# A change to a kernel

A Trainium2 kernel in Tile. Each change is traced through the code before it is run; then its result is given, and at the end why.

## The inputs

From the reference program:

~~~python
D_MODEL = 1024
BATCH = 1
SEQ = 512
DEPTH = 2
EPS = 1e-6
D_FF = 4 * D_MODEL
CONV_CH = D_MODEL // 2
CONV_WIDTH = 31
ATTN_HEAD_DIM = 64
ATTN_HEADS = (D_MODEL // 2) // ATTN_HEAD_DIM
ATTN_WIDTH = ATTN_HEADS * ATTN_HEAD_DIM
MOBA_BLOCK = 256
MOBA_TOP_K = 3
MOBA_Q_CHUNK = 32
AB_IN_WIDTH = 2 * CONV_CH + 3 * ATTN_WIDTH
AB_OUT_WIDTH = CONV_CH + ATTN_WIDTH
LRU_WIDTH = D_MODEL
LRU_HEADS = 8
LRU_BLOCK = LRU_WIDTH // LRU_HEADS
LRU_CONV_WIDTH = 4
LRU_C = 8.0
N_EVEN = (DEPTH + 1) // 2
N_ODD = DEPTH // 2
CHUNK = 64
N_META = 16
ROPE_THETA = 10000.0
A_HEADS = 4
A_DK = 128
A_DV = 128
A_CONV = 4
B_HEADS = 4
B_DH = 128
IDX_HEADS = 8
IDX_DIM = 64
TOPK_MAX = 256
TOPK_DIV = 4
Q_BLOCK = 64
D_FF_2 = 2816
FFN_CONV = 3
A_WIDTH = A_HEADS * A_DV
B_WIDTH = B_HEADS * B_DH
IN_SPLITS = (A_HEADS * A_DK, A_HEADS * A_DK, A_WIDTH, A_WIDTH, A_HEADS, A_HEADS,
             B_WIDTH, B_DH, B_DH, IDX_HEADS * IDX_DIM, IDX_DIM, IDX_HEADS)
IN_COLS = sum(IN_SPLITS)
def setup_inputs(seed=0):
    out = dict(first_inputs(seed))
    for name, value in second_inputs(seed + 1).items():
        if name != "x":
            out[name + "_2"] = value
    return out
def setup_inputs(seed=0):
    import zlib
    import numpy as np
    out = dict(_drawn_inputs(seed))
    spreads = {}
    factors = {'ab_ln_g': 3.021,
     'ab_ln_b': 5.101,
     'c_b_r': 8.0,
     'c_b_i': 8.0,
     'a_out_norm_2': 5.944,
     'q_norm_2': 8.0,
     'k_norm_2': 8.0,
     'kidx_norm_2': 5.868,
     'norm_ffn_2': 2.877}
    for name, (base, spread) in spreads.items():
        noise = np.random.default_rng([zlib.crc32(name.encode()), seed]).standard_normal(out[name].shape)
        drawn = base * np.exp(spread * noise) if base else spread * noise
        out[name] = __import__('jax').numpy.asarray(drawn.astype(out[name].dtype))
    for name, factor in factors.items():
        out[name] = (out[name] * factor).astype(out[name].dtype)
    return out
~~~

## The kernel

This version passes the check below. Parts that the changes do not touch are left out, as marked.

~~~python
import math
from contextlib import ExitStack
import numpy as np
import concourse.bass as bass
import concourse.tile as tile
from concourse import mybir
F32 = mybir.dt.float32
F32R = mybir.dt.float32r
I32 = mybir.dt.int32
AF = mybir.ActivationFunctionType
ALU = mybir.AluOpType
AX = mybir.AxisListType
PSUM = bass.MemoryType.PSUM
P = 128
D = 1024
KB = D // P
S = 512
META = 16
T2 = S + META
EPS = 1e-6
NEG = -1.0e30
SQ2PI = math.sqrt(2.0 / math.pi)
class K:
    def __init__(self, ctx, tc, a):
        self.tc, self.nc, self.a = tc, tc.nc, a
        self.V, self.S, self.G, self.PE = tc.nc.vector, tc.nc.scalar, tc.nc.gpsimd, tc.nc.tensor
# ... lines 27 to 32 stand in the diff
        return f"{s}_{self.n}"
    def t(self, pool, shape, tag, dt=F32, bufs=None):
        kw = {} if bufs is None else {"bufs": bufs}
        return pool.tile(shape, dt, name=self.name(tag), tag=tag, **kw)
    def setup(self):
        nc, cp = self.nc, self.cp
        self.ident = cp.tile([P, P], F32, name="ident")
# ... lines 40 to 61 left out
    def cols(self, name, i, n):
        c, o = self.vec[name]
# ... lines 64 to 82 stand in the diff
        if T == S:
            if self.wide:
                ps = self.t(self.pp, [P, 2, 512], "mm", bufs=2)[:, 0, :]
            else:
                ps = self.t(self.pp, [P, 512], "mm", bufs=4)
            return ps, [(ps, 0, S)], ps
        ps = self.t(self.pp, [P, 2, 512], "mm", bufs=2)
        h = T2 // 2
# ... lines 91 to 112 stand in the diff
        else:
            self.S.copy(hi, x)
        (lo_engine or self.V).tensor_tensor(lo, x, hi.bitcast(F32), op=ALU.subtract)
    def norm_begin(self, T):
        self.xparts = [(self.t(self.xp, [P, T2], f"xh{k}", F32R)[:, :T],
                        self.t(self.xp, [P, T2], f"xl{k}", F32R)[:, :T]) for k in range(KB)]
# ... lines 119 to 121 left out
        hi, lo = self.xparts[kb]
        self.S.activation(hi, x, AF.Copy, scale=gain)
        self.V.scalar_tensor_tensor(lo, x, gain, hi.bitcast(F32), op0=ALU.mult, op1=ALU.subtract)
# ... lines 125 to 131 left out
        V = self.V
# ... lines 133 to 135 left out
        V.tensor_scalar(yi, xi, 1, None, op0=ALU.logical_shift_right)
        V.tensor_scalar(yi, yi, -1.0, float(0x5f3759df), op0=ALU.mult, op1=ALU.add)
        for _ in range(4):
# ... lines 139 to 147 left out
        ps = self.aux()
        for i, t0, n in self.tok_tiles(T):
# ... lines 150 to 157 left out
        dg = self.t(self.sp, [P, 4, P], "diag", bufs=1)
        self.V.tensor_tensor(dg, self.ident[:, None, :].to_broadcast([P, 4, P]),
                             r[:, :4, None].to_broadcast([P, 4, P]), op=ALU.mult)
        ps = self.aux()
        self.PE.matmul(ps, lhsT=self.ones, rhs=dg.rearrange("p a b -> p (a b)"), start=True, stop=True)
# ... lines 163 to 173 left out
        self.rT = self.rsqrt(c, list(c.shape), "rn")
        self.rbc = self.spread(self.rT, T, "rbc")
    def load_x(self, nxt):
# ... lines 177 to 179 left out
        with self.tc.tile_pool(name="xin", bufs=1) as xi:
# ... lines 181 to 190 left out
    def residual(self, nb, ps, T, half=False):
        x = self.x[nb][:, T2 - T:]
        self.V.scalar_tensor_tensor(self.v3(x, T), ps, 0.5 if half else 1.0, self.v3(x, T), op0=ALU.mult, op1=ALU.add)
    def mixer_ab(self, nxt):
# ... lines 195 to 201 stand in the diff
            self.nc.scalar.dma_start(tab, a["c_alibi"])
# ... lines 203 to 237 left out
            self.dense(w_in[:, 512:1024], self.xparts, S, ev_gate)
            qk = [self.t(mp, [P, S], f"qk{b}") for b in range(8)]
# ... lines 240 to 255 stand in the diff
                o = self.t(wk, [P, 512], "attno")
# ... lines 257 to 269 stand in the diff
                    V.reciprocal(m[:, 3:4], m[:, 2:3])
# ... lines 271 to 277 stand in the diff
                        PE.matmul(po[:, :64], lhsT=pts[:, P * j:P * j + P], rhs=vt[j][:, 64 * h:64 * h + 64],
                                  start=j == 0, stop=j == i)
                    S_.activation(o[:, 64 * h:64 * h + 64], po[:, :64], AF.Copy, scale=m[:, 3:4])
                pt = self.aux()
# ... lines 282 to 305 left out
            for b in range(4):
# ... lines 307 to 312 left out
                S_.activation(t, y, AF.Tanh)
# ... lines 314 to 346 stand in the diff
            V.tensor_tensor(r2, self.rbc, self.rbc, op=ALU.mult)
            parts = self.xparts
            for half in range(2):
                hid = [(self.t(hp, [P, S], f"hh{b}", F32R), self.t(hp, [P, S], f"hl{b}", F32R)) for b in range(16)]
# ... lines 351 to 358 left out
                def down(nb, ps):
                    t = self.t(wk, [P, S], "down")
                    V.tensor_tensor(t, ps, r2, op=ALU.mult)
# ... lines 362 to 374 stand in the diff
            wi = self.t(mp, [P, 8, P], "wi")
# ... lines 376 to 378 left out
            sp = self.softplus(mp, lam, -1.0, [P, 8])
# ... lines 380 to 417 left out
            def ev_g(b, ps):
                g = self.t(wk, [P, S], "gg")
                u = self.t(wk, [P, S], "gu")
                V.tensor_tensor(g, ps, self.rbc, op=ALU.mult)
                S_.activation(u, g, AF.Square)
                V.tensor_scalar(u, u, 0.044715 * SQ2PI, SQ2PI, op0=ALU.mult, op1=ALU.add)
                G.tensor_tensor(u, u, g, op=ALU.mult)
                S_.activation(u, u, AF.Tanh)
                V.scalar_tensor_tensor(g, u, 1.0, g, op0=ALU.add, op1=ALU.mult)
                V.scalar_tensor_tensor(g, g, 0.5, h[b], op0=ALU.mult, op1=ALU.mult)
                yp[b] = (self.t(mp, [P, S], f"wt{b}", F32R), self.t(mp, [P, S], f"yl{b}", F32R))
                self.split(g, *yp[b])
# ... lines 430 to 437 left out
        V, S_ = self.V, self.S
# ... lines 439 to 444 left out
        V.tensor_tensor(e, e, x, op=ALU.min)
        S_.activation(e, e, AF.Exp)
        V.tensor_scalar(u, e, 1.0, None, op0=ALU.add)
        S_.activation(l, u, AF.Ln)
        V.tensor_scalar(d, u, 1.0, None, op0=ALU.subtract)
        V.tensor_scalar(r, d, 0.0, None, op0=ALU.is_equal)
        V.tensor_tensor(l, l, r, op=ALU.add)
        V.tensor_tensor(d, d, r, op=ALU.add)
        V.reciprocal(d, d)
        V.tensor_tensor(l, l, d, op=ALU.mult)
        V.tensor_tensor(l, l, e, op=ALU.mult)
        V.tensor_scalar(r, x, sign, 0.0, op0=ALU.mult, op1=ALU.max)
        V.tensor_tensor(r, r, l, op=ALU.add)
        return r
    def load_meta(self):
        with self.tc.tile_pool(name="meta", bufs=1) as mp:
# ... lines 461 to 471 left out
        self.sacc1 = self.t(self.xp, [P, T2], "sacc1")[:, :S]
    def turn_block(self, kb):
        S_, V, G = self.S, self.V, self.G
        x, m = self.x[kb][:, META:], self.x[kb][:, :META]
        hi, lo = self.xparts[kb]
        gain, fin, gg = self.col("norm_mix", kb), self.col("final_norm", kb), self.gg[:, kb:kb + 1]
        S_.activation(hi[:, META:], x, AF.Copy, scale=gg)
        V.scalar_tensor_tensor(lo[:, META:], x, gg, hi[:, META:].bitcast(F32), op0=ALU.mult, op1=ALU.subtract)
# ... lines 480 to 486 stand in the diff
        if kb:
            G.tensor_tensor(self.sacc, self.sacc, sq, op=ALU.add)
            G.tensor_tensor(self.sacc1, self.sacc1, s1, op=ALU.add)
    def turn_end(self):
        V = self.V
# ... lines 492 to 494 left out
        V.tensor_tensor(q, r1, r1, op=ALU.mult)
        V.tensor_tensor(c[:, :4], c[:, :4], q, op=ALU.mult)
        V.tensor_scalar(c, c, EPS, None, op0=ALU.add)
        rT = self.rsqrt(c, [P, 5], "rn")
        V.tensor_tensor(rT[:, :4], rT[:, :4], r1, op=ALU.mult)
        self.rT = rT
        self.rbc = self.spread(rT, T2, "rbc")
        f = self.spread(r1, S, "sacc1")
        for k in range(KB):
            x = self.x[k][:, META:]
# ... lines 505 to 515 stand in the diff
        a, V, S_, G, PE, nc = self.a, self.V, self.S, self.G, self.PE, self.nc
        w_in = a["w_in_2"][l]
        H4 = range(4)
        tiles = [(4, 0, META)] + [(i, META + P * i, P) for i in range(4)]
# ... lines 520 to 526 stand in the diff
            es1 = ExitStack()
# ... lines 528 to 533 stand in the diff
                nc.scalar.dma_start(tabI[i], a["c_ropeI"][i])
                nc.scalar.dma_start(tabA[i], a["c_ropeA"][i])
            tabT = self.t(ip, [P, 2, 5, 32], "tabT")
            nc.scalar.dma_start(tabT, a["c_ropeT"])
# ... lines 538 to 546 stand in the diff
            nc.sync.dma_start(r3(raw)[:, :, 8:80], wv[:, :, 3336:3408])
            S_.copy(hi[:, :640], raw[:, :640])
            V.tensor_tensor(lo[:, :640], raw[:, :640], hi[:, :640].bitcast(F32), op=ALU.subtract)
            view, halves, ps = self.mm(T2)
            for k in range(KB):
                xh, xl = self.xparts[k]
# ... lines 553 to 612 left out
            def ev_qk(name, h, out):
                def ev(b, ps):
                    hh = h + b
                    p5 = self.aux()
                    squares(ps, 0, p5)
                    V.tensor_copy(sq5[:, hh, :4], p5[:, :4])
                    V.tensor_copy(sq5[:META, hh, 4:5], p5[:META, 4:5])
                    raw = self.t(wk, [P, 3 + T2], "ax")[:, :T2]
                    S_.activation(self.v3(raw, T2), ps, AF.Copy, scale=self.col(name, l))
                    self.rope(raw, tabA, self.rotA, out[b], wk)
                return ev
            def ev_v(b, ps):
                raw = self.t(wk, [P, 3 + T2], "ax")[:, :T2]
                S_.copy(self.v3(raw, T2), ps)
                for i, t0, n in tiles:
# ... lines 628 to 637 stand in the diff
            qsc = self.t(sm, [P, 5, 5], "qsc")
            V.tensor_tensor(qsc, f5, rT[:, None, :].to_broadcast([P, 5, 5]), op=ALU.mult)
            kbc = self.spread(qsc[:, 4, :], T2, "sacc")
            V.tensor_tensor(kT, kT, kbc, op=ALU.mult)
            qn = self.t(sm, [P, 5, 4], "qn")
# ... lines 643 to 649 stand in the diff
                for h in range(8):
# ... lines 651 to 656 left out
                    if h == 0:
                        V.tensor_scalar(sc, t[:, :W], iw[:, i, h:h + 1], None, op0=ALU.mult)
# ... lines 659 to 664 stand in the diff
            G.memset(cs5, 4.0)
            def ev_a(b, ps):
# ... lines 667 to 685 left out
            def ev_z(b, ps):
                z = self.t(wk, [P, T2], "ac")
                t = self.t(wk, [P, T2], "sqq")
# ... lines 689 to 707 stand in the diff
                    V.max(m8, src)
                    if it < 15:
                        V.match_replace(out=w, in_to_replace=m8, in_values=src, imm_value=-3.0e38)
# ... lines 711 to 770 stand in the diff
            T = lambda n: self.t(sm, T54, n)
# ... lines 772 to 810 left out
# ... lines 811 to 817 stand in the diff
                return x[:n, :4 * n].rearrange("p (h c) -> p h c", h=4)
            def h128(x, n):
                return x[:n].rearrange("p (h c) -> p h c", h=4)
            def dn_prep(i, t0, n):
                d = lambda tag, bufs=None: self.t(dp, [P, 4, P], tag, bufs=bufs)
                b4 = lambda x, m: x[:n, i, :, None].to_broadcast([n, 4, m])
# ... lines 824 to 839 stand in the diff
                for h in H4:
                    PE.matmul(hn(pg, n)[:, h, :], lhsT=self.ones[:n, :n], rhs=dg[:n, h, :n], start=True, stop=True)
                dec = d("dec")
                for h in H4:
                    V.scalar_tensor_tensor(dec[:n, h, :n], hn(pg, n)[:, h, :], gc[:n, i, h:h + 1], self.mneg[:n, :n],
                                           op0=ALU.subtract, op1=ALU.add)
                S_.activation(dec[:n, :, :n], dec[:n, :, :n], AF.Exp)
# ... lines 847 to 853 stand in the diff
                pkk = self.aux()
                for h in H4:
                    PE.matmul(hn(pkk, n)[:, h, :], lhsT=k2[h][:, t0:t0 + n], rhs=k2[h][:, t0:t0 + n], start=True, stop=True)
                mt = dec
# ... lines 858 to 863 stand in the diff
                    PE.matmul(hn(pb, n)[:, h, :], lhsT=self.ones[:n, :n], rhs=db[:n, h, :n], start=True, stop=True)
                V.tensor_tensor(mt[:n, :, :n], mt[:n, :, :n], hn(pb, n), op=ALU.mult)
                X, XT = d("X"), d("XT")
# ... lines 867 to 873 stand in the diff
                        p0 = self.aux()
                        for h in H4:
                            PE.transpose(hn(p0, n)[:, h, :], ct[:n, h, :n], self.ident[:n, :n])
                        V.tensor_tensor(X[:n, :, :n], idb, hn(p0, n), op=ALU.subtract)
                        V.tensor_tensor(XT[:n, :, :n], idb, ct[:n, :, :n], op=ALU.subtract)
                    else:
# ... lines 880 to 886 stand in the diff
                            for h in H4:
# ... lines 888 to 896 left out
                for h in H4:
                    PE.matmul(pu[:, h, :], lhsT=XT[:n, h, :n], rhs=vb[:n, h, :], start=True, stop=True)
                u = vb
                S_.copy(u[:n], pu)
                pw = self.aux()
                pw = pw[:, :4 * n].rearrange("p (h c) -> p h c", h=4)
                for h in H4:
# ... lines 904 to 916 stand in the diff
                        PE.matmul(p1[:, h, :], lhsT=wT[:, h, :n], rhs=st_[:, h, :], start=True, stop=True)
                    V.tensor_tensor(u[:n], u[:n], p1, op=ALU.subtract)
# ... lines 919 to 932 stand in the diff
                if st_ is not None:
# ... lines 934 to 937 left out
                    V.tensor_tensor(o[:n], o[:n], po, op=ALU.add)
# ... lines 939 to 945 stand in the diff
# ... lines 946 to 950 left out
# ... lines 951 to 957 stand in the diff
                    hi, lo = oparts[h]
                    S_.copy(hi[:, t0:t0 + n], t[:, h, :n])
# ... lines 960 to 965 stand in the diff
            for b in range(8):
                cs = slice(P * b, P * b + P)
                t = []
                for br, wn in enumerate(("w_branch_a_2", "w_branch_b_2")):
                    wh, wl = self.weight(a[wn][l][:, cs], 4, P)
# ... lines 971 to 973 left out
                    for k in H4:
                        xh, xl = oparts[4 * br + k]
# ... lines 976 to 979 left out
                    V.scalar_tensor_tensor(self.v3(g, T2), self.v3(g, T2), 1.0, view, op0=ALU.add, op1=ALU.mult)
# ... lines 981 to 991 stand in the diff
        w_up, w_down = a["w_up_2"][l], a["w_down_2"][l]
# ... lines 993 to 999 stand in the diff
            V.tensor_scalar(rh, self.rbc, 0.5, None, op0=ALU.mult)
            parts = self.xparts
            rbc = self.rbc
            TD = S if out is not None else T2
            for half in range(2):
                hid = [(self.t(hp, [P, T2], f"hh{b}", F32R), self.t(hp, [P, T2], f"hl{b}", F32R)) for b in range(NB)]
# ... lines 1006 to 1031 left out
                def down(nb, ps):
# ... lines 1033 to 1036 left out
                    if half:
                        if out is None:
                            nxt.block(nb)
# ... lines 1040 to 1046 stand in the diff
        def put(nb, pool):
# ... lines 1048 to 1063 left out
        self.mask0 = ld("mask0", [P, P], a["c_mask"][2])
        self.lmask = ld("lmask", [P, 7, P], a["c_mask"][3:10].rearrange("a p c -> p a c"))
        self.bgh = cp.tile([P, 32], F32, name="bgh")
# ... lines 1067 to 1069 left out
        self.k, self.name, self.l, self.T = k, name, l, T
# ... lines 1071 to 1092 left out
    rot = np.zeros((2, P, P), f4)
    for m in range(P):
        k = m + 64 if m < 64 else m - 64
        rot[0, k, m] = -1.0 if m < 64 else 1.0
        k = m + 32 if m % 64 < 32 else m - 32
        rot[1, k, m] = -1.0 if m % 64 < 32 else 1.0
# ... lines 1099 to 1110 left out
def body(tc, a, out):
    with ExitStack() as ctx:
# ... lines 1113 to 1118 stand in the diff
        with tc.tile_pool(name="ps1", bufs=1, space=PSUM) as k.pp:
# ... lines 1120 to 1138 left out
        with tc.tile_pool(name="ps2", bufs=1, space=PSUM) as k.pp:
# ... lines 1140 to 1158 left out
~~~

## The check

Each version is built for the chip and then run in the instruction-level simulator with its race detector on. The run must end, and the outputs must be finite and agree with the reference within bounds. A version can fail by a data race, a semaphore race, a deadlock, NaN or inf, wrong values, a read of memory that it has not written, or a refusal by the build. The simulator fills memory that was never written with NaN and refuses most reads of bytes that still belong to an earlier tile. Tile gives a tile its slot at its first write; tiles of one tag take their slots in the order in which the code first writes them, while other ready work may be reordered; a deadlock over slots is found when the kernel is built.

## Change 1, to the kernel above

~~~diff
--- before.py
+++ after.py
@@ -27,6 +27,8 @@
         self.cp = ctx.enter_context(tc.tile_pool(name="const", bufs=1))
         self.xp = ctx.enter_context(tc.tile_pool(name="xp", bufs=1))
         self.sp = ctx.enter_context(tc.tile_pool(name="sp", bufs=2))
+        self.wp = ctx.enter_context(tc.tile_pool(name="wp", bufs=2))
+        self.lo = tc.nc.vector
         self.n = 0
     def name(self, s):
         self.n += 1
@@ -64,19 +66,15 @@
         return c[:, o + i:o + i + n]
     def aux(self, shape=None):
         return self.t(self.pp, [P, 512] if shape is None else shape, "aux", bufs=4)
-    def weights(self, es, cols, raw=2):
-        self.n += 1
-        self.wp = es.enter_context(self.tc.tile_pool(name=f"wp{self.n}", bufs=2, reuse_waits="tile"))
-        self.wn, self.wraw = cols, raw
     def weight(self, ap, kb, cols, lo_engine=None):
-        raw = self.t(self.wp, [P, self.wn], "wraw", bufs=self.wraw)
-        hi = self.t(self.wp, [P, self.wn], "whi", F32R)
-        lo = self.t(self.wp, [P, self.wn], "wlo", F32R)
+        raw = self.t(self.wp, [P, KB * P], "wraw", bufs=3)
+        hi = self.t(self.wp, [P, KB * P], "whi", F32R)
+        lo = self.t(self.wp, [P, KB * P], "wlo", F32R)
         n = kb * cols
         self.nc.sync.dma_start(raw[:, :n].rearrange("p (k c) -> p k c", k=kb),
                                ap.rearrange("(k p) c -> p k c", p=P))
         self.S.copy(hi[:, :n], raw[:, :n])
-        (lo_engine or self.V).tensor_tensor(lo[:, :n], raw[:, :n], hi[:, :n].bitcast(F32), op=ALU.subtract)
+        (lo_engine or self.lo).tensor_tensor(lo[:, :n], raw[:, :n], hi[:, :n].bitcast(F32), op=ALU.subtract)
         r = lambda x: x[:, :n].rearrange("p (k c) -> p k c", k=kb)
         return r(hi), r(lo)
     def mm(self, T):
@@ -91,22 +89,22 @@
         return ps[:, :, :h], [(ps[:, 0, :h], 0, h), (ps[:, 1, :h], h, T2)], ps
     def v3(self, x, T):
         return x if T == S else x.rearrange("p (a t) -> p a t", a=2)
-    def dense(self, w, parts, T, evac, cols=256, lo_engine=None, first=0):
+    def dense(self, w, parts, T, evac, first=0, order=None):
         kb = len(parts)
-        n = w.shape[1]
-        for c0 in range(0, n, cols):
-            c1 = min(n, c0 + cols)
-            wh, wl = self.weight(w[:, c0:c1], kb, c1 - c0, lo_engine)
-            for b0 in range(0, c1 - c0, P):
-                m = min(P, c1 - c0 - b0)
-                view, halves, ps = self.mm(T)
-                for k in range(kb):
+        for b in range(w.shape[1] // P):
+            view, halves, ps = self.mm(T)
+            n = 0
+            for k0 in range(0, kb, KB):
+                k1 = min(kb, k0 + KB)
+                wh, wl = self.weight(w[P * k0:P * k1, P * b:P * b + P], k1 - k0, P)
+                for k in order or range(k0, k1):
                     xh, xl = parts[k]
-                    for j, (wt, xt) in enumerate(((wh, xh), (wh, xl), (wl, xh))):
+                    for wt, xt in ((wh, xh), (wh, xl), (wl, xh)):
                         for o, t0, t1 in halves:
-                            self.PE.matmul(o[:m], lhsT=wt[:, k, b0:b0 + m], rhs=xt[:, t0:t1],
-                                           start=k == 0 and j == 0, stop=k == kb - 1 and j == 2)
-                evac(first + (c0 + b0) // P, view)
+                            self.PE.matmul(o, lhsT=wt[:, k - k0, :], rhs=xt[:, t0:t1],
+                                           start=n == 0, stop=n == 3 * kb - 1)
+                        n += 1
+            evac(first + b, view)
     def split(self, x, hi, lo, lo_engine=None, hi_engine=None):
         if hi_engine is self.V:
             self.V.tensor_copy(hi, x)
@@ -195,7 +193,6 @@
         a, V, S_, G, PE = self.a, self.V, self.S, self.G, self.PE
         w_in, w_out = a["ab_w_in"][0], a["ab_w_out"][0]
         with ExitStack() as es:
-            self.weights(es, 2048)
             mp = es.enter_context(self.tc.tile_pool(name="ab", bufs=1))
             wk = es.enter_context(self.tc.tile_pool(name="abw", bufs=2))
             tab = self.t(mp, [P, 512], "tab")
@@ -240,16 +237,15 @@
             self.dense(w_in[:, 1024:2048], self.xparts, S,
                        lambda b, ps: V.tensor_tensor(qk[b], ps, self.rbc, op=ALU.mult))
             vt = [self.t(mp, [P, 512], f"vt{i}") for i in range(4)]
-            for c in range(2):
-                wh, wl = self.weight(w_in[:, 2048 + 256 * c:2304 + 256 * c], KB, 256)
+            def ev_v(b, ps):
+                t = self.t(wk, [P, S], "gate")
+                V.tensor_tensor(t, ps, self.rbc, op=ALU.mult)
+                pt = self.aux()
                 for i in range(4):
-                    ps = self.t(self.pp, [P, 512], "mm", bufs=4)
-                    for k in range(KB):
-                        xh, xl = self.xparts[k]
-                        for j, (xt, wt) in enumerate(((xh, wh), (xl, wh), (xh, wl))):
-                            PE.matmul(ps[:, :256], lhsT=xt[:, P * i:P * i + P], rhs=wt[:, k, :],
-                                      start=k == 0 and j == 0, stop=k == KB - 1 and j == 2)
-                    S_.activation(vt[i][:, 256 * c:256 * c + 256], ps[:, :256], AF.Copy, scale=self.rT[:, i:i + 1])
+                    PE.transpose(pt[:, P * i:P * i + P], t[:, P * i:P * i + P], self.ident)
+                for i in range(4):
+                    S_.copy(vt[i][:, P * b:P * b + P], pt[:, P * i:P * i + P])
+            self.dense(w_in[:, 2048:2560], self.xparts, S, ev_v)
             yp = [None] * 4 + [(self.t(mp, [P, S], f"yh{b}", F32R), self.t(mp, [P, S], f"yl{b}", F32R)) for b in range(4)]
             for i in range(4):
                 W = P * (i + 1)
@@ -257,13 +253,13 @@
                 for h in range(8):
                     r0 = 64 * (h % 2)
                     q, k = qk[h // 2], qk[4 + h // 2]
-                    ps = self.aux()
+                    ps = self.t(self.pp, [P, 512], "mm", bufs=4)
                     PE.matmul(ps[:, :W], lhsT=q[r0:r0 + 64, P * i:P * i + P], rhs=k[r0:r0 + 64, :W],
                               start=True, stop=True)
-                    s = self.t(wk, [P, 512], "attns")
+                    s = self.t(self.xp, [P, T2], f"xh{h}")[:, :512]
                     V.scalar_tensor_tensor(s[:, :W], tab[:, 512 - W:], 8.0 * 2.0 ** -(h + 1), ps[:, :W],
                                            op0=ALU.mult, op1=ALU.add)
-                    m = self.t(wk, [P, 4], "attnm")
+                    m = self.t(wk, [P, 4], "attnm", bufs=8)
                     V.tensor_reduce(m[:, 0:1], s[:, :W], axis=AX.X, op=ALU.max)
                     V.tensor_scalar(m[:, 1:2], m[:, 0:1], -0.125, None, op0=ALU.mult)
                     S_.activation(s[:, :W], s[:, :W], AF.Exp, bias=m[:, 1:2], scale=0.125, accum_out=m[:, 2:3])
@@ -271,7 +267,7 @@
                     pt = self.aux()
                     for j in range(i + 1):
                         PE.transpose(pt[:, P * j:P * j + P], s[:, P * j:P * j + P], self.ident)
-                    pts = self.t(wk, [P, 512], "attnp")
+                    pts = self.t(self.xp, [P, T2], f"xl{h}")[:, :512]
                     S_.copy(pts[:, :W], pt[:, :W])
                     po = self.aux()
                     for j in range(i + 1):
@@ -314,33 +310,16 @@
                 V.scalar_tensor_tensor(y, t, 1.0, y, op0=ALU.add, op1=ALU.mult)
                 yp[b] = (self.t(mp, [P, S], f"qk{4 + b}", F32R), self.t(mp, [P, S], f"vt{b}", F32R))
                 self.split(y, *yp[b])
-            order = [4, 5, 6, 7, 0, 1, 2, 3]
             nxt.begin()
             def ev(nb, ps):
                 self.residual(nb, ps, S)
                 nxt.block(nb)
-            self.dense_rows(w_out, [yp[i] for i in order], order, S, ev)
+            self.dense(w_out, yp, S, ev, order=[4, 5, 6, 7, 0, 1, 2, 3])
             nxt.end()
-    def dense_rows(self, w, parts, order, T, evac):
-        self.dense(w, [p for _, p in sorted(zip(order, parts))], T, evac) if order == sorted(order) else \
-            self._dense_rows(w, parts, order, T, evac)
-    def _dense_rows(self, w, parts, order, T, evac):
-        kb = len(order)
-        for c0 in range(0, w.shape[1], 256):
-            wh, wl = self.weight(w[:, c0:c0 + 256], kb, 256)
-            for b0 in (0, P):
-                view, halves, ps = self.mm(T)
-                for i, (k, (xh, xl)) in enumerate(zip(order, parts)):
-                    for j, (wt, xt) in enumerate(((wh, xh), (wh, xl), (wl, xh))):
-                        for o, t0, t1 in halves:
-                            self.PE.matmul(o, lhsT=wt[:, k, b0:b0 + P], rhs=xt[:, t0:t1],
-                                           start=i == 0 and j == 0, stop=i == kb - 1 and j == 2)
-                evac((c0 + b0) // P, view)
     def mlp1(self, l, nxt):
         a, V, S_, G = self.a, self.V, self.S, self.G
         w_up, w_down = a["w_up"][l], a["w_down"][l]
         with ExitStack() as es:
-            self.weights(es, 2048)
             hp = es.enter_context(self.tc.tile_pool(name="hid", bufs=1))
             wk = es.enter_context(self.tc.tile_pool(name="hidw", bufs=2))
             r2 = self.t(hp, [P, S], "r2")
@@ -362,13 +341,12 @@
                     V.tensor_tensor(self.x[nb][:, META:], self.x[nb][:, META:], t, op=ALU.add)
                     if half:
                         nxt.block(nb)
-                self.dense(w_down[2048 * half:2048 * half + 2048, :], hid, S, down, cols=P)
+                self.dense(w_down[2048 * half:2048 * half + 2048, :], hid, S, down)
             nxt.end()
     def mixer_c(self, nxt):
         a, V, S_, G, PE = self.a, self.V, self.S, self.G, self.PE
         w_in, w_out = a["c_w_in"][0], a["c_w_out"][0]
         with ExitStack() as es:
-            self.weights(es, 2048)
             mp = es.enter_context(self.tc.tile_pool(name="lru", bufs=1))
             wk = es.enter_context(self.tc.tile_pool(name="lruw", bufs=2))
             wr = self.t(mp, [P, 8, P], "wr")
@@ -480,7 +458,7 @@
         S_.activation(hi[:, :META], m, AF.Copy, scale=gain)
         V.scalar_tensor_tensor(lo[:, :META], m, gain, hi[:, :META].bitcast(F32), op0=ALU.mult, op1=ALU.subtract)
         sq = self.sacc if kb == 0 else self.t(self.sp, [P, T2], "sq")
-        s1 = self.sacc1 if kb == 0 else self.t(self.sp, [P, T2], "sq1", bufs=1)[:, :S]
+        s1 = self.sacc1 if kb == 0 else self.t(self.sp, [P, 4, P], "diag", bufs=1).rearrange("p a b -> p (a b)")
         S_.activation(sq[:, META:], x, AF.Square, scale=fin)
         S_.activation(sq[:, :META], m, AF.Square)
         S_.activation(s1, x, AF.Square)
@@ -505,11 +483,12 @@
             V.scalar_tensor_tensor(x, x, self.col("final_norm", k), f, op0=ALU.mult, op1=ALU.mult)
     def rope(self, raw, tab, rot, out, pool):
         h = T2 // 2
-        ps = self.t(self.pp, [P, 2, 512], "mm", bufs=2)
+        t = self.t(pool, [P, T2], "ac")
         for a in range(2):
-            self.PE.matmul(ps[:, a, :h], lhsT=rot, rhs=raw[:, h * a:h * a + h], start=True, stop=True)
-        t = self.t(pool, [P, T2], "ac")
-        self.V.tensor_tensor(self.v3(t, T2), ps[:, :, :h], self.v3(tab[1], T2), op=ALU.mult)
+            ps = self.aux()
+            c = slice(h * a, h * a + h)
+            self.PE.matmul(ps[:, :h], lhsT=rot, rhs=raw[:, c], start=True, stop=True)
+            self.V.tensor_tensor(t[:, c], ps[:, :h], tab[1][:, c], op=ALU.mult)
         self.G.tensor_tensor(raw, raw, tab[0], op=ALU.mult)
         self.V.tensor_tensor(out, raw, t, op=ALU.add)
     def mixer_2(self, l, nxt):
@@ -520,7 +499,6 @@
         with ExitStack() as es:
             pool = lambda name, bufs=1, e=es: e.enter_context(
                 self.tc.tile_pool(name=f"{name}{l}", bufs=bufs, reuse_waits="tile"))
-            self.weights(es, 1024)
             wk = pool("m2w", 2)
             mp = pool("m2")
             sm = pool("m2s")
@@ -528,6 +506,9 @@
             ap = pool("m2a", 1, es1)
             es2 = ExitStack()
             ip = pool("m2i", 1, es2)
+            xd = self.xd
+            for b in range(KB):
+                nc.scalar.dma_start(xd[l, b], self.x[b])
             tabA = [self.t(ip, [P, T2], f"tabA{i}") for i in range(2)]
             tabI = [self.t(ip, [P, T2], f"tabI{i}") for i in range(2)]
             for i in range(2):
@@ -538,9 +519,9 @@
             rows = self.t(sm, [P, 72], "rows")
             for o, n, av in ((0, 4, a["a_log_2"][l]), (4, 4, a["dt_bias_2"][l]), (8, 64, a["kidx_norm_2"][l])):
                 nc.scalar.dma_start(rows[:, o:o + n], bass.AP(tensor=av.tensor, offset=av.offset, ap=[[0, P], [1, n]]))
-            raw = self.t(self.wp, [P, self.wn], "wraw", bufs=self.wraw)
-            hi = self.t(self.wp, [P, self.wn], "whi", F32R)
-            lo = self.t(self.wp, [P, self.wn], "wlo", F32R)
+            raw = self.t(self.wp, [P, KB * P], "wraw", bufs=3)
+            hi = self.t(self.wp, [P, KB * P], "whi", F32R)
+            lo = self.t(self.wp, [P, KB * P], "wlo", F32R)
             r3 = lambda x: x[:, :640].rearrange("p (k c) -> p k c", k=KB)
             wv = w_in.rearrange("(k p) c -> p k c", p=P)
             nc.sync.dma_start(r3(raw)[:, :, 0:8], wv[:, :, 2048:2056])
@@ -628,10 +609,10 @@
                     pv = self.aux()
                     PE.transpose(pv[:n, :P], raw[:, t0:t0 + n], self.ident)
                     S_.activation(vt[:n, i, :], pv[:n, :P], AF.Copy, scale=rT[:n, i:i + 1])
-            self.dense(w_in[:, 2824:3336], self.xparts, T2, ev_iq, cols=P)
-            self.dense(w_in[:, 2568:2696], self.xparts, T2, ev_qk("k_norm", 4, [kT]), cols=P)
-            self.dense(w_in[:, 2056:2568], self.xparts, T2, ev_qk("q_norm", 0, qT), cols=P)
-            self.dense(w_in[:, 2696:2824], self.xparts, T2, ev_v, cols=P)
+            self.dense(w_in[:, 2824:3336], self.xparts, T2, ev_iq)
+            self.dense(w_in[:, 2568:2696], self.xparts, T2, ev_qk("k_norm", 4, [kT]))
+            self.dense(w_in[:, 2056:2568], self.xparts, T2, ev_qk("q_norm", 0, qT))
+            self.dense(w_in[:, 2696:2824], self.xparts, T2, ev_v)
             V.scalar_tensor_tensor(sq5, sq5, 1.0 / P, rr[:, None, :].to_broadcast([P, 5, 5]), op0=ALU.mult, op1=ALU.mult)
             V.tensor_scalar(sq5, sq5, EPS, None, op0=ALU.add)
             f5 = self.rsqrt(sq5, [P, 5, 5], "f5")
@@ -643,7 +624,7 @@
             qp = self.t(sm, [P, 5, 4], "qp")
             V.tensor_scalar(qp, qsc[:, :4, :].rearrange("p h i -> p i h"), P ** -0.5, None, op0=ALU.mult)
             V.tensor_scalar(qn, qp, -1.0, None, op0=ALU.mult)
-            score = [None] + [self.t(ip, [P, P * (i + 1)], f"score{i}") for i in range(1, 4)]
+            score = [None] + [self.t(ap, [P, P * (i + 1)], f"score{i}") for i in range(1, 4)]
             for i in range(1, 4):
                 W = P * (i + 1)
                 sc = score[i]
@@ -659,6 +640,7 @@
                     else:
                         V.scalar_tensor_tensor(sc, t[:, :W], iw[:, i, h:h + 1], sc, op0=ALU.mult, op1=ALU.add)
                 G.memset(sc[:64, W - 64:], -3.0e38)
+            es2.close()
             qkv = [self.t(mp, [P, T2], f"qkv{b}") for b in range(12)]
             sz = [self.t(mp, [P, T2], f"sz{b}") for b in H4]
             cs5 = self.t(sm, [P, 8, 5], "cs5")
@@ -689,19 +671,13 @@
                 V.tensor_tensor(self.v3(z, T2), ps, self.v3(self.rbc, T2), op=ALU.mult)
                 S_.activation(t, z, AF.Tanh, scale=0.5)
                 V.scalar_tensor_tensor(sz[b], t, 1.0, z, op0=ALU.add, op1=ALU.mult)
-            self.dense(w_in[:, 0:1536], self.xparts, T2, ev_a, cols=P)
-            self.dense(w_in[:, 1536:2048], self.xparts, T2, ev_z, cols=P)
-            gd = self.gd
-            def ev_g(b, ps):
-                g = self.t(wk, [P, T2], "ac")
-                V.tensor_tensor(self.v3(g, T2), ps, self.v3(self.rbc, T2), op=ALU.mult)
-                S_.activation(g, g, AF.Tanh, bias=self.bgh[:, 16 * l + b:16 * l + b + 1], scale=0.5)
-                nc.scalar.dma_start(gd[l, b], g)
-            self.dense(a["w_gate_2"][l], self.xparts, T2, ev_g, cols=P)
-            mask = [self.mask0] + [self.t(ap, [P, P * (i + 1)], f"mask{i}") for i in range(1, 4)]
-            for i in range(1, 4):
+            self.dense(w_in[:, 0:1536], self.xparts, T2, ev_a)
+            self.dense(w_in[:, 1536:2048], self.xparts, T2, ev_z)
+            tp = pool("m2t", 2, es1)
+            mask = [self.mask0] + score[1:]
+            def select(i):
                 W = P * (i + 1)
-                w = self.t(wk, [P, 512], "selw")[:, :W]
+                w = self.t(tp, [P, 512], "selw", bufs=3)[:, :W]
                 m8 = self.t(wk, [P, 8], "m8", bufs=3)
                 src = score[i]
                 for it in range(16):
@@ -711,60 +687,61 @@
                         src = w
                 thr = m8[:, 7:8]
                 n1 = self.t(wk, [P, 1], "seln")
-                gt = mask[i]
+                gt = self.t(tp, [P, 512], "selw", bufs=3)[:, :W]
                 V.tensor_scalar(gt, score[i], thr, 0.0, op0=ALU.is_gt, op1=ALU.add, accum_out=n1)
                 V.tensor_scalar(n1, n1, -1.0, 128.0, op0=ALU.mult, op1=ALU.add)
                 V.tensor_scalar(w, score[i], thr, None, op0=ALU.is_equal)
-                cum = self.t(wk, [P, T2], "sqq")[:, :512][:, :W]
+                cum = self.t(tp, [P, 512], "selw", bufs=3)[:, :W]
                 V.tensor_tensor_scan(cum, w, w, 0.0, op0=ALU.add, op1=ALU.max)
                 V.scalar_tensor_tensor(w, cum, n1, w, op0=ALU.is_le, op1=ALU.mult)
                 V.tensor_tensor(gt, gt, w, op=ALU.add)
-                V.tensor_scalar(gt, gt, 1.0, -NEG, op0=ALU.subtract, op1=ALU.mult)
-            es2.close()
-            dp = pool("m2t", 2, es1)
-            oparts = [(self.t(self.xp, [P, T2], f"xh{b}", F32R), self.t(self.xp, [P, T2], f"xl{b}", F32R)) for b in range(8)]
+                V.tensor_scalar(score[i], gt, 1.0, -NEG, op0=ALU.subtract, op1=ALU.mult)
+            ob = [self.t(self.xp, [P, T2], f"x{h}") for h in H4]
             def attend(i, t0, n):
                 W = META if n == META else META + P * (i + 1)
-                s = self.t(dp, [P, 4, T2], "s", bufs=1)
-                pm = self.aux()
-                for h in H4:
-                    PE.matmul(pm[:n, META * h:META * h + META], lhsT=qT[h][:, t0:t0 + n], rhs=kT[:, :META],
-                              start=True, stop=True)
-                V.tensor_copy(s[:n, :, :META], pm[:n, :64].rearrange("p (h c) -> p h c", h=4))
-                if W > META:
-                    for h in H4:
-                        ps = self.aux()
-                        PE.matmul(ps[:, :W - META], lhsT=qT[h][:, t0:t0 + n], rhs=kT[:, META:W], start=True, stop=True)
-                        V.tensor_tensor(s[:, h, META:W], ps[:, :W - META], mask[i], op=ALU.add)
-                m = self.t(wk, [P, 3, 4], "attm")
-                V.tensor_reduce(m[:n, 0, :], s[:n, :, :W], axis=AX.X, op=ALU.max)
-                V.tensor_tensor(m[:n, 0, :], m[:n, 0, :], qn[:n, i, :], op=ALU.mult)
-                for h in H4:
-                    S_.activation(s[:n, h, :W], s[:n, h, :W], AF.Exp, bias=m[:n, 0, h:h + 1],
-                                  scale=qp[:n, i, h:h + 1], accum_out=m[:n, 1, h:h + 1])
-                V.reciprocal(m[:n, 2, :], m[:n, 1, :])
-                po = self.aux()[:, :4 * n].rearrange("p (h c) -> p h c", h=4)
-                for h in H4:
-                    V.tensor_scalar(s[:n, h, :W], s[:n, h, :W], m[:n, 2, h:h + 1], None, op0=ALU.mult)
-                    pmt = self.aux()
-                    PE.transpose(pmt[:META, :n], s[:n, h, :META], self.ident[:n, :n])
-                    tm = self.t(dp, [META, P], "ptm")
-                    S_.copy(tm[:, :n], pmt[:META, :n])
+                for hp in range(2):
+                    hs = (2 * hp, 2 * hp + 1)
+                    s = self.t(tp, [P, 2, T2], "s", bufs=3)
+                    pm = self.aux()
+                    for j, h in enumerate(hs):
+                        PE.matmul(pm[:n, META * j:META * j + META], lhsT=qT[h][:, t0:t0 + n], rhs=kT[:, :META],
+                                  start=True, stop=True)
+                    V.tensor_copy(s[:n, :, :META], pm[:n, :2 * META].rearrange("p (h c) -> p h c", h=2))
                     if W > META:
-                        ptr = self.aux()
-                        for j in range(i + 1):
-                            PE.transpose(ptr[:, P * j:P * j + P], s[:, h, META + P * j:META + P * j + P], self.ident)
-                        tp = self.t(dp, [P, 512], "ptr")
-                        S_.copy(tp[:, :W - META], ptr[:, :W - META])
-                    PE.matmul(po[:, h, :], lhsT=vt[:META, 4, :], rhs=tm[:, :n], start=True, stop=W == META)
-                    if W > META:
-                        for j in range(i + 1):
-                            PE.matmul(po[:, h, :], lhsT=vt[:, j, :], rhs=tp[:, P * j:P * j + P], start=False, stop=j == i)
-                for h in H4:
-                    hi, lo = oparts[4 + h]
-                    S_.copy(hi[:, t0:t0 + n], po[:, h, :])
-                    V.tensor_tensor(lo[:, t0:t0 + n], po[:, h, :], hi[:, t0:t0 + n].bitcast(F32), op=ALU.subtract)
+                        for j, h in enumerate(hs):
+                            ps = self.aux()
+                            PE.matmul(ps[:, :W - META], lhsT=qT[h][:, t0:t0 + n], rhs=kT[:, META:W],
+                                      start=True, stop=True)
+                            V.tensor_tensor(s[:, j, META:W], ps[:, :W - META], mask[i], op=ALU.add)
+                    m = self.t(wk, [P, 3, 2], "attm", bufs=4)
+                    V.tensor_reduce(m[:n, 0, :], s[:n, :, :W], axis=AX.X, op=ALU.max)
+                    V.tensor_tensor(m[:n, 0, :], m[:n, 0, :], qn[:n, i, 2 * hp:2 * hp + 2], op=ALU.mult)
+                    for j, h in enumerate(hs):
+                        S_.activation(s[:n, j, :W], s[:n, j, :W], AF.Exp, bias=m[:n, 0, j:j + 1],
+                                      scale=qp[:n, i, h:h + 1], accum_out=m[:n, 1, j:j + 1])
+                    V.reciprocal(m[:n, 2, :], m[:n, 1, :])
+                    po = self.aux()[:, :2 * n].rearrange("p (h c) -> p h c", h=2)
+                    for j, h in enumerate(hs):
+                        V.tensor_scalar(s[:n, j, :W], s[:n, j, :W], m[:n, 2, j:j + 1], None, op0=ALU.mult)
+                        pmt = self.aux()
+                        PE.transpose(pmt[:META, :n], s[:n, j, :META], self.ident[:n, :n])
+                        tm = self.t(tp, [META, P], "ptm")
+                        S_.copy(tm[:, :n], pmt[:META, :n])
+                        PE.matmul(po[:, j, :], lhsT=vt[:META, 4, :], rhs=tm[:, :n], start=True, stop=W == META)
+                        if W > META:
+                            ptr = self.aux()
+                            for c in range(i + 1):
+                                PE.transpose(ptr[:, P * c:P * c + P], s[:, j, META + P * c:META + P * c + P], self.ident)
+                            pt = self.t(tp, [P, 512], "ptr")
+                            S_.copy(pt[:, :W - META], ptr[:, :W - META])
+                            for c in range(i + 1):
+                                PE.matmul(po[:, j, :], lhsT=vt[:, c, :], rhs=pt[:, P * c:P * c + P],
+                                          start=False, stop=c == i)
+                    for j, h in enumerate(hs):
+                        S_.copy(ob[h][:, t0:t0 + n], po[:, j, :])
             for t in tiles:
+                if 1 <= t[0] < 4:
+                    select(t[0])
                 attend(*t)
             es1.close()
             T54 = [P, 5, 4]
@@ -811,7 +788,7 @@
             V.tensor_scalar(s2, s2, 1.0 / P, None, op0=ALU.mult)
             hg = self.t(sm, [P, 1], "hg")
             V.tensor_scalar(hg, self.col("a_out_norm", l), 0.5, None, op0=ALU.mult)
-            dp = pool("m2d", 2)
+            dp = pool("m2d", 3)
             q2, k2, v2 = qkv[0:4], qkv[4:8], qkv[8:12]
             prep = {}
             def hn(x, n):
@@ -824,16 +801,14 @@
                 pk = h128(self.aux(), n)
                 for h in H4:
                     PE.transpose(pk[:, h, :], k2[h][:, t0:t0 + n], self.ident)
-                kbe, kd, vb = d("kbe", 3), d("kd", 3), d("vb", 3)
+                kbe, vb = d("kbe", 4), d("vb", 4)
                 V.tensor_tensor(kbe[:n], pk, b4(be, P), op=ALU.mult)
-                for h in H4:
-                    S_.activation(kd[:n, h, :], pk[:, h, :], AF.Copy, scale=kd_[:n, i, h:h + 1])
                 pv = h128(self.aux(), n)
                 for h in H4:
                     PE.transpose(pv[:, h, :], v2[h][:, t0:t0 + n], self.ident)
                 for h in H4:
                     S_.activation(vb[:n, h, :], pv[:, h, :], AF.Copy, scale=vb_[:n, i, h:h + 1])
-                dg, db = d("dg"), d("dg")
+                dg = d("dg", 1)
                 idb = self.ident[:n, None, :n].to_broadcast([n, 4, n])
                 G.tensor_tensor(dg[:n, :, :n], idb, b4(gc, n), op=ALU.mult)
                 pg = self.aux()
@@ -847,7 +822,7 @@
                 pq = self.aux()
                 for h in H4:
                     PE.matmul(hn(pq, n)[:, h, :], lhsT=k2[h][:, t0:t0 + n], rhs=q2[h][:, t0:t0 + n], start=True, stop=True)
-                qkT = d("qkT", 3)
+                qkT = d("qkT", 4)
                 for h in H4:
                     V.scalar_tensor_tensor(qkT[:n, h, :n], hn(pq, n)[:, h, :], hk[:n, i, h:h + 1], dec[:n, h, :n],
                                            op0=ALU.mult, op1=ALU.mult)
@@ -858,6 +833,7 @@
                 for h in H4:
                     V.scalar_tensor_tensor(mt[:n, h, :n], hn(pkk, n)[:, h, :], hk[:n, i, h:h + 1], dec[:n, h, :n],
                                            op0=ALU.mult, op1=ALU.mult)
+                db = d("dg", 1)
                 G.tensor_tensor(db[:n, :, :n], idb, b4(by, n), op=ALU.mult)
                 pb = self.aux()
                 for h in H4:
@@ -867,7 +843,7 @@
                 lev = 0
                 while (1 << lev) < n:
                     last = (2 << lev) >= n
-                    ct = d("ct")
+                    ct = d("ct", 2)
                     G.tensor_tensor(ct[:n, :, :n], mt[:n, :, :n],
                                     self.lmask[:n, lev, None, :n].to_broadcast([n, 4, n]), op=ALU.mult)
                     if lev == 0:
@@ -880,7 +856,7 @@
                         p1 = self.aux()
                         for h in H4:
                             PE.matmul(hn(p1, n)[:, h, :], lhsT=ct[:n, h, :n], rhs=X[:n, h, :n], start=True, stop=True)
-                        t1 = d("t1")
+                        t1 = d("t1", 2)
                         S_.copy(t1[:n, :, :n], hn(p1, n))
                         if not last:
                             p2 = self.aux()
@@ -904,13 +880,21 @@
                     PE.matmul(pw[:, h, :], lhsT=kbe[:n, h, :], rhs=XT[:n, h, :n], start=True, stop=True)
                 wT = kbe
                 S_.copy(wT[:, :, :n], pw)
-                prep[i] = (u, wT, kd, qkT)
-            state = [None]
+                prep[i] = (u, wT, qkT)
+            state, n_step = [None], [0]
             def dn_step(i, t0, n):
-                u, wT, kd, qkT = prep[i]
+                u, wT, qkT = prep[i]
                 d = lambda tag, bufs=None: self.t(dp, [P, 4, P], tag, bufs=bufs)
                 b4 = lambda x, m: x[:n, i, :, None].to_broadcast([n, 4, m])
                 st_ = state[0]
+                xt = lambda b: self.t(self.xp, [P, T2], f"x{b}")[:, :512].rearrange("p (h c) -> p h c", h=4)
+                kd, new = xt(4 + n_step[0] % 2), xt(6 + n_step[0] % 2)
+                n_step[0] += 1
+                pk = h128(self.aux(), n)
+                for h in H4:
+                    PE.transpose(pk[:, h, :], k2[h][:, t0:t0 + n], self.ident)
+                for h in H4:
+                    S_.activation(kd[:n, h, :], pk[:, h, :], AF.Copy, scale=kd_[:n, i, h:h + 1])
                 if st_ is not None:
                     p1 = h128(self.aux(), n)
                     for h in H4:
@@ -919,14 +903,13 @@
                 pS = h128(self.aux(), P)
                 for h in H4:
                     PE.matmul(pS[:, h, :], lhsT=kd[:n, h, :], rhs=u[:n, h, :], start=True, stop=True)
-                new = d("state")
                 if st_ is None:
                     V.tensor_copy(new, pS)
                 else:
                     G.tensor_tensor(new, st_, el[:, i, :, None].to_broadcast([P, 4, P]), op=ALU.mult)
                     V.tensor_tensor(new, new, pS, op=ALU.add)
                 state[0] = new
-                o = d("ct")
+                o = d("ct", 2)
                 po = h128(self.aux(), n)
                 for h in H4:
                     PE.matmul(po[:, h, :], lhsT=qkT[:n, h, :n], rhs=u[:n, h, :], start=True, stop=True)
@@ -939,7 +922,7 @@
                 else:
                     V.tensor_copy(o[:n], po)
                 ss = self.t(wk, [P, 4], "oss")
-                sqt = d("dg")
+                sqt = d("dg", 1)
                 for h in H4:
                     S_.activation(sqt[:n, h, :], o[:n, h, :], AF.Square, accum_out=ss[:n, h:h + 1])
                 c = self.t(wk, [P, 4], "osc")
@@ -951,7 +934,7 @@
                 pt = self.aux()[:, :4 * n].rearrange("p (h c) -> p h c", h=4)
                 for h in H4:
                     PE.transpose(pt[:, h, :], o[:n, h, :], self.ident[:n, :n])
-                t = d("t1")
+                t = d("t1", 2)
                 for h in H4:
                     V.scalar_tensor_tensor(t[:, h, :n], pt[:, h, :], hg, sz[h][:, t0:t0 + n], op0=ALU.mult, op1=ALU.mult)
                 for h in H4:
@@ -960,6 +943,17 @@
                     G.tensor_tensor(lo[:, t0:t0 + n], t[:, h, :n], hi[:, t0:t0 + n].bitcast(F32), op=ALU.subtract)
             for t in tiles:
                 dn_prep(*t)
+            gd = self.gd
+            def ev_g(b, ps):
+                g = self.t(wk, [P, T2], "ac")
+                V.tensor_tensor(self.v3(g, T2), ps, self.v3(self.rbc, T2), op=ALU.mult)
+                S_.activation(g, g, AF.Tanh, bias=self.bgh[:, 16 * l + b:16 * l + b + 1], scale=0.5)
+                nc.scalar.dma_start(gd[l, b], g)
+            self.dense(a["w_gate_2"][l], self.xparts, T2, ev_g)
+            oparts = [(self.t(self.xp, [P, T2], f"xh{b}", F32R), self.t(self.xp, [P, T2], f"xl{b}", F32R)) for b in range(8)]
+            for h in H4:
+                self.split(ob[h], *oparts[4 + h])
+            for t in tiles:
                 dn_step(*t)
             yt = [self.t(mp, [P, T2], n, F32R) for n in [f"qkv{b}" for b in range(12)] + [f"sz{b}" for b in H4]]
             y = list(zip(yt[:8], yt[8:]))
@@ -981,11 +975,14 @@
                     t.append(g)
                 V.tensor_tensor(t[0], t[0], t[1], op=ALU.add)
                 self.split(t[0], *y[b])
+            self.x = [self.t(self.xp, [P, T2], f"x{b}") for b in range(KB)]
+            for b in range(KB):
+                nc.scalar.dma_start(self.x[b], xd[l, b])
             nxt.begin()
             def ev(nb, ps):
                 self.residual(nb, ps, T2, half=True)
                 nxt.block(nb)
-            self.dense(a["w_out_2"][l], y, T2, ev, cols=P)
+            self.dense(a["w_out_2"][l], y, T2, ev)
             nxt.end()
     def mlp2(self, l, nxt, out=None):
         a, V, S_, G = self.a, self.V, self.S, self.G
@@ -993,7 +990,6 @@
         F = w_up.shape[1] // 2
         NB = F // P // 2
         with ExitStack() as es:
-            self.weights(es, 2048)
             hp = es.enter_context(self.tc.tile_pool(name=f"hid2{l}", bufs=1))
             wk = es.enter_context(self.tc.tile_pool(name=f"hid2w{l}", bufs=2))
             rh = self.t(hp, [P, T2], "rh")
@@ -1040,7 +1036,7 @@
                         else:
                             out(nb, wk)
                 hv = hid if TD == T2 else [(h[:, META:], l_[:, META:]) for h, l_ in hid]
-                self.dense(w_down[F // 2 * half:F // 2 * half + F // 2, :], hv, TD, down, cols=P)
+                self.dense(w_down[F // 2 * half:F // 2 * half + F // 2, :], hv, TD, down)
             if out is None:
                 nxt.end()
     def store(self, out):
@@ -1113,6 +1109,7 @@
         k = K(ctx, tc, a)
         dr = ctx.enter_context(tc.tile_pool(name="dr", bufs=1, space=bass.MemoryType.DRAM))
         k.gd = dr.tile([2, 16, P, T2], F32, name="gd")
+        k.xd = dr.tile([2, KB, P, T2], F32, name="xd")
         rows = lambda n: a[n].rearrange("a (r p) -> (a r) p", p=P)
         rows3 = lambda n: a[n].rearrange("l j (r p) -> (l j r) p", p=P)
         fn = a["final_norm"].rearrange("(r p) -> r p", p=P)
~~~

### Trace

1. Hunks in order.
 - `__init__`: permanent pool `wp`, and `self.lo`.
 - `weights` removed. `weight` uses 1024-column tiles, `wraw` 3 slots, `whi`/`wlo` 2 each.
 - `dense`: one 128-column block at a time, K in groups of 8, optional `order`.
 - mixer_ab: values come through `ev_v` and transposes. Scores go to "mm", `s` to `xh{h}`, `pts` to `xl{h}`. `dense_rows` goes.
 - mlp1, mixer_c, mlp2: `self.weights` and `cols` dropped.
 - `turn_block`: `s1` takes tag "diag".
 - `rope`: two `aux` tiles replace one "mm" pair.
 - mixer_2: x spilled to DRAM `xd` and reloaded; scores move from `ip` to `ap`; `es2` closes earlier; selection moves into the attention loop; attention runs by head pairs into `ob` on x0..x3.
 - Delta part: `m2d` default 3; kbe, vb, qkT 4 slots; dg 1; ct, t1 2; `kd` and `new` on x4..x7; all preps before all steps, with the gate projection between.
 - `body`: allocates `xd`.

2. `dense` with kb=8: k0=0, n runs 0..23, start at n=0, stop at 23. With kb=16: groups 0..8 and 8..16, `wt[:, k - k0, :]` index 0..7, stop at n=47. With kb=11 (2816/128/2): groups of 8 and 3, second slice `w[1024:1408]`, stop at n=32. The `order` call has kb=8, so k0=0 and `parts[k]` is `yp[k]` with weight row-block k, the pairing that `_dense_rows` made. Closed. The 4-block branch weights need 512 columns of 1024.

3. `ev_v` in mixer_ab. The projection yields channels by tokens, `t` is scaled by `self.rbc` over tokens, and four transposes fill `pt[:, P*i:...]`, all 512 columns. The copies write `vt[i][:, P*b:P*b+P]` for b=0..3, covering 512 columns. The old row scale `self.rT[:, i:i+1]` is the same factor. Each V op has one PSUM input. Closed.

4. Are `xh{h}`/`xl{h}` free for attention? Their last printed readers are the dense calls, ended by `self.dense(w_in[:, 2048:2560], self.xparts, S, ev_v)`, which precede. Each `s` ends with its transposes, each `pts` with its matmuls, and h=0 of the next i reuses the slot. The next `nxt.begin()` comes later. Closed by that order.

5. `s1` on "diag": [P,4,P] viewed as 512 columns, written whole by `S_.activation(s1, x, AF.Square)`, then read by `G.tensor_tensor(self.sacc1, ...)`. Spread runs in `turn_end`, after the last block. Closed.

6. `rope`: h=264, each `ps[:, :h]` is 1056 bytes, within a 2 KiB bank. `t[:, c]` is written for c=0:264 and 264:528, the whole of T2, before `self.V.tensor_tensor(out, raw, t, ...)`. Closed.

7. `xd` and x tags. `nc.scalar.dma_start(xd[l, b], self.x[b])` reads each x before any `ob` write. `ob` covers x0..x3; steps use x4..x7; the reload `self.dma` line `nc.scalar.dma_start(self.x[b], xd[l, b])` comes after all of them. The tag of the original x tiles stands in left-out lines. State alternates x6/x7: step s writes 6+s%2 while `st_` is in the other slot. Closed as far as printed.

8. Selection: `w`, `gt`, `cum` are three live "selw" tiles in three slots, all dead at the write to `score[i]`. `select(i)` runs for i=1..3 before `attend(i)`. `ob[h]` columns: tiles cover 0:16, then 16:144 up to 400:528, so `split` reads written data. `es2` closes after the last score write and after the last use of `tabI` and `tabA`. Closed.

9. Space in the delta phase. New m2d slots: 4+4+4+1+3+3+3+2+2 = 26 of 2 KiB. Old: 12 for kbe, kd, vb, qkT, plus 14 for dg, dec, X, XT, ct, t1, state = 26. Equal. `wp` grows 4 KiB there, while "sq1" (2 KiB) and the two "selw" slots in `wk` (4 KiB) leave. No growth.

10. Live tiles across the split loops. `tiles` has 5 entries: (4,0,16) and (0..3). `dn_prep` now runs five times before the first `dn_step`. What does each prep leave live? `prep[i] = (u, wT, qkT)`, with `u = vb`, `wT = kbe`. Slots: `kbe, vb = d("kbe", 4), d("vb", 4)` and `qkT = d("qkT", 4)`. Five tiles against four slots.

11. Does the meta tile release early? For `wT`: the first step has `st_ = None`, so the p1 matmul that reads `wT` is skipped; the meta kbe slot frees after `S_.copy(wT[:, :, :n], pw)`. The count of 4 is enough for kbe. For `u`: `PE.matmul(pS[:, h, :], lhsT=kd[:n, h, :], rhs=u[:n, h, :], ...)` runs in the first step regardless of state. For `qkT`: `PE.matmul(po[:, h, :], lhsT=qkT[:n, h, :n], rhs=u[:n, h, :], ...)` does too. So meta vb and meta qkT stay live until `dn_step(4, 0, 16)`.

12. Prep number five (i=3, t0=400): can vb be first written? Slots hold meta, 0, 1, 2, each with a later reader in its step. The activation into `vb[:n, h, :]` waits for the meta step's matmuls.

13. Could the scheduler run the meta step early? That step begins `pk = h128(self.aux(), n)`. Tiles of tag "aux" are first written in code order, and this one stands after every aux of prep five. In prep five `pw` and `pu` are aux tiles; `PE.matmul(pu[:, h, :], lhsT=XT..., rhs=vb[:n, h, :], ...)` needs the fifth vb. The meta step's pk must follow `pu`, `pu` needs the fifth vb, the fifth vb needs the meta vb slot, and that needs the meta step. The cycle closes.

14. The same by slots. In prep five `pv` is held because its reader writes vb. `pq` is held because its reader writes qkT, also full. `pkk` is held because `mt = dec` overwrites what the qkT op must read first. `pb` is held behind the mt product. That is four of four aux banks, so `p0` has none. The gate projection between the loops uses "mm" and frees nothing here.

15. Is anything in the gate part also stuck? `oparts` on `xh{b}` follows `self.dense(a["w_gate_2"][l], self.xparts, ...)`, which reads no tile of the preps, so it is independent of the cycle and gives no escape.

16. Weighing. The slot cycle on vb (and on qkT) is present on every schedule, at the first mixer_2, and is found when the kernel is built. No printed shape or operand gives an earlier refusal, and no wrong value was found. The forecast is a deadlock over slots: five prepared tiles, four buffers, with the freeing step behind them in aux order.

Verdict before the run: it deadlocks (chance of passing: 3 in 100).

### Result

The version deadlocked.

~~~text
DeadlockException: Deadlock detected!
Tile csum_4060_24972 (needed by I-24973, InstMemset from kernel.py::151) is waiting for a slot of tag 'csum' of pool 'sp' (bufs=2); all of that tag's slots are held by csum_2588_14568, csum_3014_18712.
Tile ax_2456_13552 (needed by I-13553, InstDMACopy from kernel.py::966) is waiting for a slot of tag 'ax' of pool 'm2w0' (bufs=2); all of that tag's slots are held by ax_2446_13481, ax_2451_13515.
Tile vb_2213_11900 (needed by I-11907, InstActivation from kernel.py::810) is waiting for a slot of tag 'vb' of pool 'm2d0' (bufs=4); all of that tag's slots are held by vb_2040_11163, vb_2072_11300, vb_2119_11500, vb_2166_11700.
Tile qkT_2219_11929 (needed by I-11930, InstTensorScalarPtr from kernel.py::827) is waiting for a slot of tag 'qkT' of pool 'm2d0' (bufs=4); all of that tag's slots are held by qkT_2046_11192, qkT_2078_11329, qkT_2125_11529, qkT_2172_11729.
Tile whi_2454_13547 (needed by I-13550, InstTensorCopy from kernel.py::76) is waiting for a slot of tag 'whi' of pool 'wp' (bufs=2); all of that tag's slots are held by whi_2444_13476, whi_2449_13510.
Tile wraw_2468_13651 (needed by I-13654, InstDMACopy from kernel.py::74) is waiting for a slot of tag 'wraw' of pool 'wp' (bufs=3); all of that tag's slots are held by wraw_2453_13546, wraw_2458_13580, wraw_2463_13617.
If the tiles on a line above must be live at the same time, raise bufs= for their tag or give some of them another tag.
  line 1152, in kernel: with tile.TileContext(nc) as tc:
~~~

## Trying a fix

Steps 10 to 14 found this: `vb_2213` and `qkT_2219` belong to the fifth prep, and four earlier tiles hold each tag's `bufs=4`. Both tags need five slots; trimming `X` and `XT` to two keeps `m2d` at 26. The csum, ax, whi and wraw lines are likely downstream waits.

~~~diff
--- before.py
+++ after.py
@@ -802,5 +802,5 @@
                 for h in H4:
                     PE.transpose(pk[:, h, :], k2[h][:, t0:t0 + n], self.ident)
-                kbe, vb = d("kbe", 4), d("vb", 4)
+                kbe, vb = d("kbe", 4), d("vb", 5)
                 V.tensor_tensor(kbe[:n], pk, b4(be, P), op=ALU.mult)
                 pv = h128(self.aux(), n)
@@ -823,5 +823,5 @@
                 for h in H4:
                     PE.matmul(hn(pq, n)[:, h, :], lhsT=k2[h][:, t0:t0 + n], rhs=q2[h][:, t0:t0 + n], start=True, stop=True)
-                qkT = d("qkT", 4)
+                qkT = d("qkT", 5)
                 for h in H4:
                     V.scalar_tensor_tensor(qkT[:n, h, :n], hn(pq, n)[:, h, :], hk[:n, i, h:h + 1], dec[:n, h, :n],
@@ -840,5 +840,5 @@
                     PE.matmul(hn(pb, n)[:, h, :], lhsT=self.ones[:n, :n], rhs=db[:n, h, :n], start=True, stop=True)
                 V.tensor_tensor(mt[:n, :, :n], mt[:n, :, :n], hn(pb, n), op=ALU.mult)
-                X, XT = d("X"), d("XT")
+                X, XT = d("X", 2), d("XT", 2)
                 lev = 0
                 while (1 << lev) < n:
~~~

All five preps can now finish before the first step, so the cycle through the aux order is gone. The meta `kbe` has no reader in its step, so four slots suffice there. `X` and `XT` return to the two slots of the passing version, and the pool total stays 4+5+5+1+3+2+2+2+2 = 26. What remains is a second fault hidden behind the deadlock, in the spill, the reload or left-out lines. Chance of passing: 80 in 100.

The patched version passed the check.

The run confirms that five slots for `vb` and `qkT` clear the deadlock and that the check finds no second fault behind it; the patched version was not run on a chip. The patch cures the fault for the check. It gives up the third slot that the change gave `X` and `XT`. Whether 28 slots would have fitted was not tested, so the trim is not shown to be needed.

## Why change 1 failed

Tiles that must be live together need one slot each, unless the instruction that frees a slot can run before the next first write. Here it cannot: the check states that tiles of one tag are first written in code order, and the meta step's first `aux` tile stands after all those of the fifth prep. Before the change `dn_prep` and `dn_step` stood in one loop, so each step's aux tiles preceded those of the next prep, and three slots of `vb` and `qkT` sufficed.

On a chip. The build stops while the instructions are being ordered, so no program exists and nothing reaches a chip.

The trace in hindsight. The forecast was right. Steps 10 to 13 decided it: five preps, four slots, and the aux order that keeps the meta step behind prep five. The message has no `kbe` line, which fits step 11's reading that the meta `kbe` frees early, and the patched version passed with four `kbe` slots.

Step 7 misnames the reload with "`self.dma` line"; the code has `nc.scalar.dma_start(self.x[b], xd[l, b])`. The recounts hold: 26 slots both ways, `stop` at n=47 and n=32. Step 14's full aux banks are an added path that no message line shows. Step 7's x tag rests on left-out lines, as it says.

To carry over. When a loop that alternates producer and consumer is split into all producers and then all consumers, count for each tag the tiles the consumers still read, the short meta tile included, against its bufs. Then check whether the first consumer can start early under the order of its other tags, such as the shared PSUM tag here.
